# A change to a kernel

A Trainium2 kernel in raw Bass. Each change is traced through the code before it is run; then its result is given, and at the end why.

## The inputs

From the reference program:

~~~python
D_MODEL = 1024
BATCH = 1
SEQ = 1024
DEPTH = 2
DEC_BATCH = 8
DEC_SEQ = 8
PAST_LEN = 4096
PAGE_SIZE = 128
N_MIXERS = 2
N_ATT_LAYERS = (DEPTH + 1) // 2
N_SG_LAYERS = DEPTH // 2
HEAD_DIM = 128
N_HEADS = D_MODEL // HEAD_DIM
N_KV_HEADS = 2
GROUP = N_HEADS // N_KV_HEADS
IDX_HEADS = 4
IDX_DIM = 64
IDX_SCALE = (IDX_DIM ** -0.5) * (IDX_HEADS ** -0.5)
TOPK_MAX = 256
Q_BLOCK = 64
CHUNK = 128
SG_WIDTH = D_MODEL
SG_GROUPS = 8
SG_GROUP_DIM = SG_WIDTH // SG_GROUPS
D_FF = -(-8 * D_MODEL // (3 * 256)) * 256
ATT_SIZES = (N_HEADS * HEAD_DIM, N_KV_HEADS * HEAD_DIM, N_KV_HEADS * HEAD_DIM,
             IDX_HEADS * IDX_DIM, IDX_DIM, IDX_HEADS)
ATT_IN = sum(ATT_SIZES)
ATT_SPLITS = tuple(int(c) for c in np.cumsum(ATT_SIZES)[:-1])
EPS = 1e-6
kernel_name = "dsa_gmlp_hybrid_decode_step"
_drawn_inputs = setup_inputs
def setup_inputs(seed: int = 0) -> dict:
    key = jax.random.key(seed)
    ks = jax.random.split(key, 24)
    n_pages = PAST_LEN // PAGE_SIZE
    n_used = DEC_BATCH * n_pages
    n_pool = n_used + n_used // 4
    f32 = jnp.float32
    def nrm(k, shape, scale=1.0):
        return jax.random.normal(k, shape, f32) * scale
    perm = jax.random.permutation(ks[0], n_pool)
    page_table = perm[:n_used].reshape(DEC_BATCH, n_pages).astype(jnp.int32)
    return {
        "x_prompt": nrm(ks[1], (BATCH, SEQ, D_MODEL)),
        "x_sample": nrm(ks[2], (DEC_BATCH, DEC_SEQ, D_MODEL)),
        "cache_k": nrm(ks[3], (N_ATT_LAYERS, n_pool, PAGE_SIZE, N_KV_HEADS, HEAD_DIM)),
        "cache_v": nrm(ks[4], (N_ATT_LAYERS, n_pool, PAGE_SIZE, N_KV_HEADS, HEAD_DIM)),
        "cache_kidx": nrm(ks[5], (N_ATT_LAYERS, n_pool, PAGE_SIZE, IDX_DIM)),
        "page_table": page_table,
        "norm_mix": 1.0 + nrm(ks[6], (DEPTH, D_MODEL), 0.02),
        "norm_ffn": 1.0 + nrm(ks[7], (DEPTH, D_MODEL), 0.02),
        "att_w_in": nrm(ks[8], (N_ATT_LAYERS, D_MODEL, ATT_IN), D_MODEL ** -0.5),
        "att_q_norm": 1.0 + nrm(ks[9], (N_ATT_LAYERS, HEAD_DIM), 0.02),
        "att_k_norm": 1.0 + nrm(ks[10], (N_ATT_LAYERS, HEAD_DIM), 0.02),
        "att_w_out": nrm(ks[11], (N_ATT_LAYERS, N_HEADS * HEAD_DIM, D_MODEL), (N_HEADS * HEAD_DIM) ** -0.5),
        "sg_w_in": nrm(ks[12], (N_SG_LAYERS, D_MODEL, 2 * SG_WIDTH), D_MODEL ** -0.5),
        "sg_v_norm": 1.0 + nrm(ks[13], (N_SG_LAYERS, SG_WIDTH), 0.02),
        "sg_w_s": nrm(ks[14], (N_SG_LAYERS, SG_GROUPS, CHUNK, CHUNK), CHUNK ** -0.5),
        "sg_b_s": 1.0 + nrm(ks[15], (N_SG_LAYERS, SG_GROUPS, CHUNK), 0.1),
        "sg_w_out": nrm(ks[16], (N_SG_LAYERS, SG_WIDTH, D_MODEL), SG_WIDTH ** -0.5),
        "ffn_w_gu": nrm(ks[17], (DEPTH, D_MODEL, 2 * D_FF), D_MODEL ** -0.5),
        "ffn_w_down": nrm(ks[18], (DEPTH, D_FF, D_MODEL), D_FF ** -0.5),
    }
def setup_inputs(seed=0):
    import zlib
    import numpy as np
    out = dict(_drawn_inputs(seed))
    spreads = {}
    factors = {'norm_ffn': 2.799, 'att_q_norm': 8.0, 'sg_v_norm': 7.514, 'sg_b_s': 3.913}
    for name, (base, spread) in spreads.items():
        noise = np.random.default_rng([zlib.crc32(name.encode()), seed]).standard_normal(out[name].shape)
        drawn = base * np.exp(spread * noise) if base else spread * noise
        out[name] = __import__('jax').numpy.asarray(drawn.astype(out[name].dtype))
    for name, factor in factors.items():
        out[name] = (out[name] * factor).astype(out[name].dtype)
    return out
~~~

## The kernel

This version passes the check below. Parts that the changes do not touch are left out, as marked.

~~~python
from contextlib import ExitStack
import numpy as np
import concourse.bass as bass
from concourse import mybir
F32 = mybir.dt.float32
F32R = mybir.dt.float32r
BF16 = mybir.dt.bfloat16
I32 = mybir.dt.int32
ALU = mybir.AluOpType
ACT = mybir.ActivationFunctionType
AX = mybir.AxisListType
P = 128
D = 1024
KT = D // P
SEQ = 1024
NB, NQ = 8, 8
NS = NB * NQ
TOK = SEQ + NS
PAST, PAGE = 4096, 128
PAGES = PAST // PAGE
POOL = NB * PAGES + NB * PAGES // 4
HD = 128
NH, NKV = 8, 2
GR = NH // NKV
IH, ID = 4, 64
TOPK = 256
DFF = 2816
FT = DFF // P
EPS = 1e-6
ATT_SCALE = HD ** -0.5
IDX_SCALE = (ID ** -0.5) * (IH ** -0.5)
LOWEST = -3.0e38
CHUNKS = ((0, 364), (364, 364), (728, 360))
NC3 = len(CHUNKS)
NTT = SEQ // P + 1
QT, KTILE, VTILE, QITILE, KITILE = 0, 8, 10, 12, 14
NPROJ = 12
KIW = ID + IH
IDX_TILES = 3
QI, KI = 0, 2
SP_TILES = tuple(range(TOPK // P, SEQ // P))
SP_OFF = {i: sum((j + 1) * P for j in SP_TILES if j < i) for i in SP_TILES}
SP_W = sum((j + 1) * P for j in SP_TILES)
MP_OFF = {i: sum((j + 1) * P for j in range(i)) for i in range(SEQ // P)}
MP_W = sum((j + 1) * P for j in range(SEQ // P))
SS_HALF = PAST // 2 + NS
UNITS = 4
GAINS = 5
LATE = 2
FOREGONE = 8
UK = PAST // UNITS // P
ROWS = PAGE // UK
class Scope:
    def __init__(self, nc, name):
        self.nc, self.name, self.ctx, self.sems = nc, name, ExitStack(), []
    def __enter__(self):
        self.ctx.__enter__()
        return self
    def __exit__(self, *a):
        self.ctx.__exit__(*a)
        for s in self.sems:
            self.nc.gpsimd.sem_clear(s)
    def sb(self, name, shape, dtype=F32, side="left"):
        return self.ctx.enter_context(self.nc.sbuf_tensor(f"{self.name}_{name}", shape, dtype, side=side))
    def ps(self, name, shape, dtype=F32):
        return self.ctx.enter_context(self.nc.psum_tensor(f"{self.name}_{name}", shape, dtype))
    def sem(self, name):
        s = self.ctx.enter_context(self.nc.semaphore(f"{self.name}_{name}"))
# ... lines 69 to 75 stand in the diff
    if count > 2:
        with eng.Fori(1, count // 2) as r:
            for s in range(2):
                step(2 * r + s, r, s, False)
class Rstd:
    def __init__(self, S, sums, columns, width, name=""):
        self.sums, self.width = sums, width
        self.mean, self.root, self.y, self.a, self.r = (S.sb(name + n, [P, columns]) for n in
                                                        ("mean", "root", "rinv", "newton", "rstd"))
        self.root_ready, self.link = S.sem(name + "root_ready"), S.sem(name + "rstd_link")
        self.READY = 6
    def scalar(self, nc, act):
        act.wait_ge(self.link, 1)
        nc.scalar.activation(self.root[:, :], self.mean[:, :], ACT.Sqrt).then_inc(self.root_ready, 1)
    def vector(self, nc, dve):
        self.begin(nc, dve)
        self.rest(nc, dve)
    def begin(self, nc, dve):
        nc.vector.tensor_scalar(self.mean[:, :], self.sums, 1.0 / self.width, EPS, ALU.mult, ALU.add).then_inc(self.link, 1)
    def rest(self, nc, dve):
        dve.wait_ge(self.root_ready, 1)
        nc.vector.reciprocal(self.y[:, :], self.root[:, :]).then_inc(self.link, 1)
        dve.wait_ge(self.link, 2)
        nc.vector.tensor_tensor(self.a[:, :], self.y[:, :], self.y[:, :], ALU.mult).then_inc(self.link, 1)
        dve.wait_ge(self.link, 3)
        nc.vector.tensor_tensor(self.a[:, :], self.a[:, :], self.mean[:, :], ALU.mult).then_inc(self.link, 1)
        dve.wait_ge(self.link, 4)
        nc.vector.tensor_scalar(self.a[:, :], self.a[:, :], -0.5, 1.5, ALU.mult, ALU.add).then_inc(self.link, 1)
        dve.wait_ge(self.link, 5)
        nc.vector.tensor_tensor(self.r[:, :], self.a[:, :], self.y[:, :], ALU.mult).then_inc(self.link, 1)
def column_sums(nc, out, squares, ones):
    for t in range(NTT):
        a = min(t * P, TOK - P)
        last = nc.tensor.matmul(out[:, t:t + 1], squares[:, a:a + P], ones[:, 0:1], start=True, stop=True)
    return last
def spread_rows(nc, out, columns, ident):
    for t in range(NTT):
        skip = t * P - min(t * P, TOK - P)
        last = nc.tensor.matmul(out[:, t * P:(t + 1) * P - skip], columns[:, t:t + 1].to_broadcast([P, P]),
                                ident[:, skip:P], start=True, stop=True)
    return last
def squares(norm, nc, act):
    for k in range(KT):
        if k >= 2:
            act.wait_ge(norm.sq_added, max(1, k - 2))
        nc.scalar.activation(norm.sq[k % 2], norm.x(k), ACT.Square).then_inc(norm.sq_ready, 1)
def add_squares(norm, nc, dve):
    dve.wait_ge(norm.sq_ready, 2)
    nc.vector.tensor_tensor(norm.acc, norm.sq[0], norm.sq[1], ALU.add).then_inc(norm.sq_added, 1)
    for k in range(2, KT):
        dve.wait_ge(norm.sq_ready, k + 1)
        dve.wait_ge(norm.sq_added, k - 1)
        nc.vector.tensor_tensor(norm.acc, norm.acc, norm.sq[k % 2], ALU.add).then_inc(norm.sq_added, 1)
class LateNorm:
    PIECES = ((0, 4, 0), (4, 8, 1), (8, NTT, 0))
    def __init__(self, S, x, gain, width, g, tmp, hi, lo, rows=None):
        self.x, self.gain, self.g, self.hi, self.lo = x, gain, g, hi, lo
        self.sq, self.acc = [tmp[:, 0, :], tmp[:, 1, :]], tmp[:, 2, :]
        self.rows = S.sb("rstd_rows", [P, TOK]) if rows is None else rows
        self.spread, self.sums = S.ps("spread", [P, 512]), S.ps("sums", [P, 512])
        self.rstd = Rstd(S, self.sums[:, 0:NTT], NTT, width)
        (self.hi_ready, self.lo_ready, self.sq_ready, self.sq_added, self.sum_ready, self.spread_ready,
         self.rows_ready) = (S.sem(n) for n in ("x_hi_ready", "x_lo_ready", "sq_ready", "sq_added", "sum_ready",
                                                "spread_ready", "rows_ready"))
        self.ROWS = len(self.PIECES)
    def high(self, nc, act):
        for k in range(KT):
            nc.scalar.activation(self.hi[:, k, :], self.x(k), ACT.Copy, scale=self.gain[:, k:k + 1]).then_inc(self.hi_ready, 1)
    def low(self, nc, dve):
        for k in range(KT):
            dve.wait_ge(self.hi_ready, k + 1)
            nc.vector.scalar_tensor_tensor(out=self.lo[:, k, :], in0=self.x(k), scalar=self.gain[:, k:k + 1],
                                           in1=self.hi[:, k, :].bitcast(F32), op0=ALU.mult,
                                           op1=ALU.subtract).then_inc(self.lo_ready, 1)
    def copy_rows(self, nc, act):
        for i, (t0, t1, bank) in enumerate(self.PIECES):
            act.wait_ge(self.spread_ready, i + 1)
            a, b = t0 * P, min(t1 * P, TOK)
            nc.scalar.activation(self.rows[:, a:b], (self.spread, self.sums)[bank][:, 0:b - a], ACT.Copy).then_inc(self.rows_ready, 1)
    def sum_columns(self, nc, pe):
        pe.wait_ge(self.sq_added, KT - 1)
        column_sums(nc, self.sums, self.acc, self.g["ones"]).then_inc(self.sum_ready, 1)
    def spread_out(self, nc, pe):
        pe.wait_ge(self.rstd.link, self.rstd.READY)
        for i, (t0, t1, bank) in enumerate(self.PIECES):
# ... lines 161 to 167 left out
            last.then_inc(self.spread_ready, 1)
# ... lines 169 to 218 left out
        block = S.block()
# ... lines 220 to 331 left out
    R = FT // 2
# ... lines 333 to 352 left out
        block = S.block()
# ... lines 354 to 541 left out
def load_stage(nc, x_prompt, x_sample, gains, x_nat, xT, g, nxt):
    TILES = SEQ // P
    with Scope(nc, "load") as S:
# ... lines 545 to 553 left out
        block = S.block()
# ... lines 555 to 562 left out
        def _(pool):
# ... lines 564 to 567 left out
            for m in (g["ident"], g["identb"]):
                nc.gpsimd.affine_select(out=m[:, :], in_=m[:, :], compare_op=ALU.not_equal, fill=1.0, base=0,
                                        pattern=[[-1, P]], channel_multiplier=1).then_inc(consts, 1)
# ... lines 571 to 620 left out
        block = S.block()
# ... lines 622 to 652 left out
def gate_stage(nc, W, own, nxt, x_parts, weight_tile, uv, gain, v_gain, x, M, w_s, b_s, g):
# ... lines 654 to 657 left out
    with Scope(nc, "sgin") as S:
# ... lines 659 to 670 left out
        block = S.block()
# ... lines 672 to 675 left out
        def _(sp):
            sp.dma_start(M.bias[:, :, :], b_s.unsqueeze(0).to_broadcast([P, KT, P])).then_inc(M.bias_loaded, 16)
            for n in range(2, COUNT):
# ... lines 679 to 681 left out
                if n == KT:
                    sp.wait_ge(small_zero, 1)
                    for b in range(NB):
                        sp.dma_start(M.small_nat[NQ * b:NQ * (b + 1), :, NQ * b:NQ * (b + 1)],
                                     w_s[:, 0:NQ, 0:NQ].rearrange("k t s -> t k s")).then_inc(M.small_loaded, 16)
# ... lines 687 to 805 left out
def mix_stage(nc, uv, x_parts, spare, M, sgv_out, g):
# ... lines 807 to 810 left out
    with Scope(nc, "mix") as S:
# ... lines 812 to 825 left out
        block = S.block()
# ... lines 827 to 834 left out
        def _(pool):
            pool.wait_ge(ws_copied, 2)
            nc.gpsimd.affine_select(out=wsT[:, :, :], in_=wsT[:, :, :], compare_op=ALU.is_ge, fill=0.0, base=0,
                                    pattern=[[0, KT], [1, P]], channel_multiplier=-1).then_inc(ws_masked, 1)
            pool.wait_ge(small_copied, 1)
            nc.gpsimd.affine_select(out=ws_small[:, :, :], in_=ws_small[:, :, :], compare_op=ALU.is_ge, fill=0.0,
                                    base=0, pattern=[[0, KT], [1, NS]], channel_multiplier=-1).then_inc(ws_masked, 1)
# ... lines 842 to 906 left out
        def _(dve):
# ... lines 908 to 917 left out
            for i, (t, h) in enumerate(steps):
# ... lines 919 to 924 left out
                else:
                    by_seq = lambda v: v.rearrange("p q (b t) -> p q b t", b=NB)
                    nc.vector.tensor_tensor(by_seq(s_i), by_seq(mixed_i),
                                            bias[:, 4 * h:4 * h + 4, 0:NQ].unsqueeze(2).to_broadcast([P, 4, NB, NQ]),
# ... lines 929 to 936 left out
    def __init__(self, S, name, sets, level, by_act, by_dve, first=0, hit=None):
# ... lines 938 to 1011 left out
class InWeights:
    ORDER = (KITILE, QITILE, QITILE + 1, KTILE, KTILE + 1) + tuple(range(QT, QT + NH)) + (VTILE, VTILE + 1)
# ... lines 1014 to 1047 left out
def index_stage(nc, W, own, weights, x_parts, rows, xT, x_kept, load_page_table, pt, pt_loaded, unit_row, units, idx, wi_row,
                tmp, gain, g):
    with Scope(nc, "index") as S:
# ... lines 1051 to 1057 left out
        block = S.block()
# ... lines 1059 to 1069 left out
        def _(pool):
            nc.gpsimd.iota(row_in_page[:, :], pattern=[[0, 1]], base=0, channel_multiplier=1).then_inc(iota_ready, 1)
# ... lines 1072 to 1138 left out
def score_stage(nc, idx, wi_row, kidx_outs, units, room, Ss, Sp, prompt_level, g):
# ... lines 1140 to 1144 left out
    with Scope(nc, "sel") as S:
        fresh = room.take(NS)[0:NS, :]
        by_key = room.take(NT * NB * NQ).rearrange("p (t b q) -> p t b q", t=NT, b=NB)
        ki_nat = room.take(NTT * ID).rearrange("p (n d) -> p n d", n=NTT)
        kxT = room.take(2 * 512).rearrange("p (s x) -> p s x", s=2)
        q_pair = room.take(NB * 2 * NQ * IH).rearrange("p (b s q h) -> p b s q h", b=NB, s=2, q=NQ)
        relu = room.low(0, 2 * 512).rearrange("p (s x) -> p s x", s=2)
        weighed = room.low(1024, 2 * UK * NQ * IH).rearrange("p (s t x) -> p s t x", s=2, t=UK)
        w_all = room.low(1536, NS * IH).rearrange("p (b q h) -> p b q h", b=NB, q=NQ)
        w_row = room.low(1792, NS * IH)[0:IH, :].rearrange("p (b q h) -> p b q h", b=NB, q=NQ)
# ... lines 1155 to 1192 left out
        block = S.block()
# ... lines 1194 to 1203 left out
        def _(pool):
# ... lines 1205 to 1209 left out
            nc.gpsimd.affine_select(out=d, in_=d, compare_op=ALU.is_ge, fill=LOWEST, base=0,
                                    pattern=[[-NQ, NB], [-1, NQ]], channel_multiplier=1).then_inc(masked, 1)
            pool.wait_ge(masked, 1)
            nc.gpsimd.affine_select(out=d, in_=d, compare_op=ALU.is_ge, fill=LOWEST, base=NQ - 1,
                                    pattern=[[NQ, NB], [0, NQ]], channel_multiplier=-1).then_inc(masked, 1)
            masks_after = {2: [2], 3: [3], 4: [4], 5: [], 6: [5], 7: [6, 7]}
            for k in range(2, len(units_) // AHEAD):
                pool.wait_ge(turned, AHEAD * (k - 1))
                units.gather(pool, k)
                for i in masks_after[k]:
                    pool.wait_ge(summed, works_to(i))
                    d = Sp[:, SP_OFF[i] + i * P:SP_OFF[i] + (i + 1) * P]
                    nc.gpsimd.affine_select(out=d, in_=d, compare_op=ALU.is_ge, fill=LOWEST, base=0,
                                            pattern=[[-1, P]], channel_multiplier=1)
# ... lines 1224 to 1324 left out
        def _(dve):
# ... lines 1326 to 1342 left out
            def weigh(i):
# ... lines 1344 to 1347 left out
                nc.vector.scalar_tensor_tensor(
                    out=weighed[:, i % 2, :, :], in0=part[i % 2][:, 0:UK * NQ * IH].rearrange("p (t x) -> p t x", t=UK),
                    scalar=0.0, in1=w_all[:, b, :, :].rearrange("p q h -> p (q h)").unsqueeze(1).to_broadcast([P, UK, NQ * IH]),
# ... lines 1351 to 1364 left out
                dve.wait_ge(nat_turned, n + 1)
                nc.vector.tensor_copy(ki_nat[0:rows(n), n, :], tr[n % 2][0:rows(n), 0:ID]).then_inc(i_copied, 1)
                add_head(n)
            dve.wait_ge(w_ready, 1)
            for i in range(len(units_)):
                for s in works_of[i]:
                    add_head(s)
                weigh(i)
                if i:
                    sum_heads(i - 1)
            sum_heads(len(units_) - 1)
class PairRstd:
    LINKS = 6
    def __init__(self, S, sums):
        self.sums, n = sums, 2 * NTT
        self.mean, self.root, self.y, self.a, self.r = (S.sb(f"head_{x}", [P, n]) for x in ("mean", "root", "rinv", "newton",
                                                                                           "rstd"))
        self.link, self.root_ready = S.sem("rstd_link"), S.sem("root_ready")
    def begin(self, nc, dve, p):
        nc.vector.tensor_scalar(self.mean[:, :], self.sums[:, 2 * NTT * p:2 * NTT * (p + 1)], 1.0 / HD, EPS, ALU.mult,
                                ALU.add).then_inc(self.link, 1)
    def scalar(self, nc, act, p):
        act.wait_ge(self.link, self.LINKS * p + 1)
        nc.scalar.activation(self.root[:, :], self.mean[:, :], ACT.Sqrt).then_inc(self.root_ready, 1)
    def rest(self, nc, dve, p):
        at = self.LINKS * p
        dve.wait_ge(self.root_ready, p + 1)
        nc.vector.reciprocal(self.y[:, :], self.root[:, :]).then_inc(self.link, 1)
        dve.wait_ge(self.link, at + 2)
        nc.vector.tensor_tensor(self.a[:, :], self.y[:, :], self.y[:, :], ALU.mult).then_inc(self.link, 1)
        dve.wait_ge(self.link, at + 3)
        nc.vector.tensor_tensor(self.a[:, :], self.a[:, :], self.mean[:, :], ALU.mult).then_inc(self.link, 1)
        dve.wait_ge(self.link, at + 4)
        nc.vector.tensor_scalar(self.a[:, :], self.a[:, :], -0.5, 1.5, ALU.mult, ALU.add).then_inc(self.link, 1)
        dve.wait_ge(self.link, at + 5)
        nc.vector.tensor_tensor(self.r[:, :], self.a[:, :], self.y[:, :], ALU.mult).then_inc(self.link, 1)
def search_stage(nc, proj, q_gain, k_gain, W, weights, x_parts, rows, v_nat, k_outs, Ss, ms, spread, r_kept, ring,
                 Sp, last_level, g):
    k_p, k_s = k_outs
    HEADS = NH + NKV
    COUNT = HEADS + NKV
    order = [KTILE, KTILE + 1] + list(range(QT, QT + NH)) + [VTILE, VTILE + 1]
    ROUNDS = Search.ROUNDS
    BY_ACT = 1152
    late_at = {at: n for n, at in enumerate(range(6, 6 + 3 * FOREGONE, 3))}
    late_end = max(late_at) + 3
    assert late_end < ROUNDS
    GROUPS = ((0, 4), (4, 8), (8, NTT))
    K_AT = {3 * m + c: i for i, (m, c) in enumerate(((5, 0), (6, 0), (6, 1), (6, 2), (7, 0), (8, 0), (8, 1), (8, 2), (9, 0)))}
    R_AT = {3 * m + (1 if m < COUNT - 1 else 0): (m - 3) // 2 for m in range(3, COUNT, 2)}
    V_AT = {3 * COUNT - 2: 0, 3 * COUNT - 1: 1}
    turns = [x for at in range(3 * COUNT) for kind, t in (("k", K_AT), ("r", R_AT), ("v", V_AT)) if at in t for x in ((kind, t[at]),)]
    turn_no = {x: e for e, x in enumerate(turns)}
    tokens = lambda t: P if t < NTT - 1 else NS
    with Scope(nc, "search") as S:
        hit_s, eq_s = S.sb("hit", [P, SS_HALF], BF16), ms
        row_buf = S.sb("row_buf", [P, 2, TOK])
        rT = S.sb("rT", [2 * NTT, P])
        gain = S.sb("gain", [P, 2])
        level, drop = S.sb("level", [P, 1]), S.sb("drop", [P, 1], I32)
        last_sets = [(Sp[:, SP_OFF[i]:SP_OFF[i] + (i + 1) * P], (i + 1) * P) for i in SP_TILES[-LATE:]]
        late = Search(S, "late", last_sets, last_level, (1, 0), (),
                      hit={1: eq_s[:, 0:last_sets[1][1]], 0: hit_s[:, BY_ACT:BY_ACT + last_sets[0][1]]})
        assert last_sets[1][1] <= BY_ACT and BY_ACT + last_sets[0][1] <= SS_HALF
        count, total, at_s, first, keep = (S.sb(n, [P, w]) for n, w in (("count", 4), ("total", 1), ("at_s", 1), ("first", 1),
                                                                         ("keep", 2)))
        k_nat = proj[:, VTILE, 0:2 * NKV * HD].rearrange("p (s x) -> p s x", s=2)
        sq = proj[:, VTILE + 1, :]
        acc = S.ps("acc", [P, 2 * NC3 * 512])
        banks = [acc[:, 512 * i:512 * (i + 1)] for i in range(2 * NC3)]
        small, tr = S.ps("small", [P, 512]), S.ps("tr", [P, 512])
        sums, r_tr = small[:, 0:HEADS * NTT], tr[0:2 * NTT, 0:P]
        R = PairRstd(S, sums)
        products, evacuated, sq_ready, sum_ready = (S.sem(n) for n in ("products", "evacuated", "sq_ready", "sum_ready"))
        r_turned, r_copied, r_stored, normed = (S.sem(n) for n in ("r_turned", "r_copied", "r_stored", "normed"))
        rows_loaded = [S.sem("rows_loaded0"), S.sem("rows_loaded1")]
        k_turned, k_copied, v_turned, v_copied = (S.sem(n) for n in ("k_turned", "k_copied", "v_turned", "v_copied"))
        k_stored = [S.sem("k_stored0"), S.sem("k_stored1")]
        begun, gain_loaded, gain_ready = S.sem("begun"), S.sem("gain_loaded"), S.sem("gain_ready")
        compared, counted, added, swapped, totalled, dropped, leveled = (
            S.sem(n) for n in ("compared", "counted", "added", "swapped", "totalled", "dropped", "leveled"))
        above, at, above_counted, crossed, tail, selected, sp_zero = (
            S.sem(n) for n in ("above", "at", "above_counted", "crossed", "tail", "selected", "sp_zero"))
        block = S.block()
        @block.sync
        def _(sp):
            def k_row(i):
                sp.wait_ge(k_copied, i + 1)
                sp.dma_start(k_p[i * P:(i + 1) * P, :] if i < NTT - 1 else k_s, k_nat[0:tokens(i), i % 2, :]
                             ).then_inc(k_stored[i % 2], 16)
            def r_rows(p):
                sp.wait_ge(r_copied, p + 1)
                sp.dma_start(r_kept[p], rT[:, :]).then_inc(r_stored, 16)
                sp.wait_ge(r_stored, 16 * (p + 1))
                for j in range(2):
                    if p:
                        sp.wait_ge(normed, 2 * p + j - 1)
                    full = r_kept[p, NTT * j:NTT * j + NTT - 1, :].rearrange("t n -> (t n)").unsqueeze(0)
                    part = r_kept[p, NTT * j + NTT - 1, P - NS:P].unsqueeze(0)
                    sp.dma_start(row_buf[:, j, 0:SEQ], full.to_broadcast([P, SEQ])).then_inc(rows_loaded[j], 16)
                    sp.dma_start(row_buf[:, j, SEQ:TOK], part.to_broadcast([P, NS])).then_inc(rows_loaded[j], 16)
            sp.dma_start(gain[:, 0:1], q_gain.unsqueeze(1)).then_inc(gain_loaded, 16)
            sp.dma_start(gain[:, 1:2], k_gain.unsqueeze(1)).then_inc(gain_loaded, 16)
            for m in range(COUNT):
                n = m + IDX_TILES + 2
                if n < COUNT + IDX_TILES:
                    sp.wait_ge(weights.lo_ready, n - 2)
                    weights.load(sp, n)
                for at in range(3 * m, 3 * m + 3):
                    if at in K_AT:
                        k_row(K_AT[at])
                    if at in R_AT:
                        r_rows(R_AT[at])
            for s in range(2):
                sp.wait_ge(k_stored[s], 16 * ((NTT + 1 - s) // 2))
        @block.gpsimd
        def _(pool):
            nc.gpsimd.memset(level[:, :], 0.0).then_inc(begun, 1)
            nc.gpsimd.memset(first[0:64, :], 0.0).then_inc(begun, 1)
            nc.gpsimd.memset(last_level[:, :], 0.0).then_inc(begun, 1)
            nc.gpsimd.memset(spread[:, :, :, :, :, :], 0.0).then_inc(sp_zero, 1)
            pool.wait_ge(sp_zero, 1)
            for pr in range(PAIRS):
                for kh in range(2):
                    d = spread[:, pr, kh, :, :, :]
                    nc.gpsimd.affine_select(out=d, in_=d, compare_op=ALU.not_equal, fill=1.0, base=-(64 * kh + 2 * NQ * pr),
                                            pattern=[[-NQ, 2], [0, NH], [-1, NQ]], channel_multiplier=1)
            pool.wait_ge(products, NC3 * COUNT)
            for u in range(OWN):
                ring.gather(pool, u)
        @block.tensor
        def _(pe):
            copied = {"k": k_copied, "r": r_copied, "v": v_copied}
            def wait_copied(kind, i):
                e = turn_no[kind, i]
                if e:
                    kind, i = turns[e - 1]
                    pe.wait_ge(copied[kind], i + 1)
            def head_sums(h):
                pe.wait_ge(sq_ready, h + 1)
                if h >= 2:
                    pe.wait_ge(R.link, R.LINKS * (h // 2 - 1) + 1)
                column_sums(nc, sums[:, h * NTT:(h + 1) * NTT], sq, g["ones"]).then_inc(sum_ready, 1)
            def turn_r(p):
                pe.wait_ge(R.link, R.LINKS * (p + 1))
                wait_copied("r", p)
                nc.tensor.transpose(r_tr, R.r[:, :], g["ident"][:, :]).then_inc(r_turned, 1)
            def turn_k(i):
                if i == 0:
                    pe.wait_ge(normed, NKV)
                wait_copied("k", i)
                for q in range(NKV):
                    last = nc.tensor.transpose(tr[0:tokens(i), q * HD:(q + 1) * HD], proj[:, KTILE + q, i * P:i * P + tokens(i)],
                                               g["ident"][:, :])
                last.then_inc(k_turned, 1)
            def turn_v(v, gr, bank):
                pe.wait_ge(evacuated, NC3 * (HEADS + v + 1))
                for i, t in enumerate(range(*GROUPS[gr])):
                    last = nc.tensor.transpose(bank[0:tokens(t), i * HD:(i + 1) * HD],
                                               proj[:, VTILE + v, t * P:t * P + tokens(t)], g["ident"][:, :])
                last.then_inc(v_turned, 1)
            for m in range(COUNT):
                s = (m + IDX_TILES) % 2
                pe.wait_ge(weights.lo_ready, m + IDX_TILES)
                for c, (a, w) in enumerate(CHUNKS):
                    if m >= 2:
                        pe.wait_ge(evacuated, NC3 * (m - 2) + c + 1)
                    for k in range(KT):
                        for j, (part, x) in enumerate(W.parts(s)):
                            last = nc.tensor.matmul(banks[NC3 * (m % 2) + c][:, 0:w], part[:, k * P:(k + 1) * P],
                                                    x_parts[x][:, k, a:a + w],
                                                    start=(k == 0 and j == 0), stop=(k == KT - 1 and j == 2))
                    last.then_inc(products, 1)
                    if c == 1 and 1 <= m <= HEADS:
                        head_sums(m - 1)
                    at = 3 * m + c
                    if at in K_AT:
                        turn_k(K_AT[at])
                    if at in R_AT:
                        turn_r(R_AT[at])
                    if at in V_AT:
                        wait_copied("v", V_AT[at])
                        turn_v(0, V_AT[at], tr)
            pe.wait_ge(R.link, R.LINKS * (HEADS // 2 - 1) + 1)
            turn_v(0, 2, small)
            for gr in range(len(GROUPS)):
                turn_v(1, gr, banks[gr])
        @block.scalar
        def _(act):
            def count_hits(n):
                act.wait_ge(compared, n + 1)
                nc.scalar.activation(hit_s[:, 0:BY_ACT], hit_s[:, 0:BY_ACT], ACT.Copy, accum_out=count[:, 0:1]).then_inc(added, 1)
            def swap(n):
                act.wait_ge(added, n + 1)
                act.wait_ge(counted, n + 1)
                for half in range(2):
                    nc.scalar.activation(count[64 * half:64 * half + 64, 2:4], count[64 - 64 * half:128 - 64 * half, 0:2], ACT.Copy
                                         ).then_inc(swapped, 1)
            def square(h):
                act.wait_ge(evacuated, NC3 * (h + 1))
                if h == 0:
                    pass
                else:
                    act.wait_ge(sum_ready, h)
                nc.scalar.activation(sq, proj[:, order[h], :], ACT.Square).then_inc(sq_ready, 1)
            def copy_r(p):
                act.wait_ge(r_turned, p + 1)
                if p:
                    act.wait_ge(r_stored, 16 * p)
                nc.scalar.activation(rT[:, :], r_tr, ACT.Copy).then_inc(r_copied, 1)
# ... lines 1575 to 1724 left out
def prompt_attention_stage(nc, proj, v_nat, Sp, level, mp, last_level, xT, x_kept, v_outs, nxt, g):
    steps = [(i, h) for i in (0, 2, 3) for h in range(NH)]
    steps += [(i, h) for h in range(NH) for i in (1, 4)]
    steps += [(i, h) for i in (5, 6, 7) for h in range(NH)]
    n_steps = len(steps)
    assert n_steps == 64 and sorted(steps) == [(i, h) for i in range(SEQ // P) for h in range(NH)]
# ... lines 1731 to 1738 left out
    with Scope(nc, "patt") as S:
# ... lines 1740 to 1759 left out
        hosts += [starts[1] + j for j in range(2 * NH - 2)]
# ... lines 1761 to 1769 left out
        block = S.block()
# ... lines 1771 to 1914 left out
PAIRS = NB // 2
PAIR_UNITS = 2 * UNITS
VALUES_LATER = 2 * UNITS + 2
def ring_uses():
    uses = [(2 * (UNITS * pr + c) + later, kind, pr, c, half) for kind, later in (("k", 0), ("v", VALUES_LATER))
            for pr in range(PAIRS) for c in range(UNITS) for half in range(2)]
# ... lines 1921 to 1938 left out
def sample_attention_stage(nc, proj, v_nat, ms, spread, ring, Sp, level, mp, g):
    NT = PAST // P + 1
    STEPS = 2 * UNITS
    BANKS = STEPS * PAIRS
# ... lines 1943 to 1961 left out
    for S in range(LAST):
# ... lines 1963 to 1965 left out
    with Scope(nc, "satt") as S:
        qs = S.sb("qs", [P, NB, NKV, GR, NQ])
# ... lines 1968 to 1989 left out
        block = S.block()
# ... lines 1991 to 1999 left out
        def _(pool):
# ... lines 2001 to 2004 left out
            for i in range(2):
                m = mp[:, MP_OFF[i]:MP_OFF[i] + (i + 1) * P]
                nc.gpsimd.affine_select(out=m, in_=m, compare_op=ALU.is_ge, fill=LOWEST, base=i * P,
                                        pattern=[[-1, (i + 1) * P]], channel_multiplier=1)
# ... lines 2009 to 2016 left out
        def _(pe):
            pe.wait_ge(q_ready, NH)
# ... lines 2019 to 2116 left out
            turn_out(PAIRS - 1)
# ... lines 2118 to 2120 left out
        def _(act):
            for h in range(NH):
# ... lines 2123 to 2150 left out
        def _(dve):
# ... lines 2152 to 2194 left out
            def place_out(pr):
                dve.wait_ge(o_turned, pr + 1)
                for half in range(2):
                    b = 2 * pr + half
                    nc.vector.tensor_copy(proj[:, QT:QT + NH, SEQ + NQ * b:SEQ + NQ * (b + 1)],
                                          o_tr[:, 64 * half:64 * half + 64].rearrange("p (h q) -> p h q", h=NH)).then_inc(done, 1)
# ... lines 2201 to 2224 left out
            scale_out(PAIRS - 1)
            place_out(PAIRS - 1)
def trunk(nc, a, o):
    with Scope(nc, "trunk") as T, nc.allow_non_contiguous_dma(reason="a few small vectors and 8 x 8 blocks"):
# ... lines 2229 to 2235 left out
        r_kept = nc.dram_tensor("r_kept", ((NH + NKV) // 2, 2 * NTT, P), F32, kind="Internal").ap()
        def parts(S, side="left"):
# ... lines 2238 to 2253 left out
        with Scope(nc, "att") as A:
# ... lines 2255 to 2274 left out
            with Scope(nc, "masks") as C:
# ... lines 2276 to 2278 left out
                spread = C.sb("spread", [P, PAIRS, 2, 2, NH, NQ], BF16)
# ... lines 2280 to 2319 left out
OUTS = {
    "y_prompt": (1, SEQ, D), "y_sample": (NB, NQ, D), "k_prompt": (1, 1, SEQ, NKV, HD), "v_prompt": (1, 1, SEQ, NKV, HD),
    "kidx_prompt": (1, 1, SEQ, ID), "k_sample": (1, NB, NQ, NKV, HD), "v_sample": (1, NB, NQ, NKV, HD),
    "kidx_sample": (1, NB, NQ, ID), "sgv_sample": (1, NB, NQ, D),
# ... lines 2324 to 2335 left out
~~~

## The check

Each version is built for the chip and then run in the instruction-level simulator with its race detector on. The run must end, and the outputs must be finite and agree with the reference within bounds. A version can fail by a data race, a semaphore race, a deadlock, NaN or inf, wrong values, a read of memory that it has not written, or a refusal by the build. The simulator fills memory that was never written with NaN and refuses most reads of bytes that still belong to an earlier tile.

## Change 1, to the kernel above

~~~diff
--- before.py
+++ after.py
@@ -69,7 +69,7 @@
         self.sems.append(s)
         return s
     def block(self):
-        return self.ctx.enter_context(self.nc.Block())
+        return self.ctx.enter_context(self.nc.Block(no_gpsimd_drain=True))
 def in_pairs(eng, count, step):
     for s in range(2):
         step(s, 0, s, True)
~~~

### Trace

1. The diff has one hunk. `Scope.block` changes from `self.nc.Block()` to `self.nc.Block(no_gpsimd_drain=True)`. Every stage opens its block through this method, so every block end is touched. No buffer, bank, shape, index or semaphore value changes. What goes is the wait for the Pool engine to go idle at block end. The other engines' drains and the meeting point of the engines are not named by the flag.

2. Which Pool instructions did that drain cover? Those whose completion nobody else waits on. In load, both `affine_select`s carry `.then_inc(consts, 1)`. In index, the `iota` carries `iota_ready`. In mix, both masks carry `ws_masked`. These have a counter for their readers, though the readers' waits are partly left out.

3. In the printed lines, unsignalled instructions remain in three places: score's masks on `Sp`, search's `affine_select`s on `spread`, and sample attention's masks on `mp`. Each is followed to its next reader.

4. Score: `masks_after = {2: [2], 3: [3], 4: [4], 5: [], 6: [5], 7: [6, 7]}`. At k=2 the gather is followed by mask 2; at k=4 by mask 4; at k=7 by masks 6 and 7, and no increment follows in the printed Pool body. Can search read `Sp` tiles 6 and 7 while those masks run? `late` takes `SP_TILES[-LATE:]`, which is tiles 6 and 7, so the bytes are the same.

5. The next Pool work in search is `memset(level...).then_inc(begun, 1)`, then `first[0:64]`, then `last_level`, each adding to `begun`. `level` and `last_level` are the inputs of the threshold searches. The Trainium skill on GPSIMD says each core takes instruction N+1 only after its own share of N, and completion needs all eight cores. The `level` memset is declared over P partitions, so its completion implies every core has ended its share of masks 6 and 7. A reader waiting for `begun` at its full value therefore comes after the masks. The wait itself sits in omitted lines 1575 to 1724, but a comparison against a memset level needs it in any case. The late comparison starts only at round 6.

6. Does Pool itself meet stale bytes across blocks? The GPSIMD warning concerns a Pool instruction reading partitions written by another core. `affine_select` on `d` reads and writes the same partitions, and `memset` reads nothing. Score's double mask on one region has `pool.wait_ge(masked, 1)` between; `spread` has `pool.wait_ge(sp_zero, 1)`. Neither depends on the block end.

7. Search: for `pr` 0 to 3 and `kh` 0 and 1, eight `affine_select`s write `spread` without a signal. Then `pool.wait_ge(products, NC3 * COUNT)` waits for 3·12 = 36, the end of all projections, and `ring.gather(pool, u)` follows. The gathers are issued from Pool, whose Q7 cores write the descriptors after their earlier instructions. `spread` is read in sample attention, whose products also need gathered keys. Descriptor generation involves a pair of cores, so this is weaker than step 5: the skill does not say that a gather's completion covers the other six cores. In time, the masks lie far ahead of the 36th product.

8. Sample attention: masks on `mp` for i=0 (128 columns) and i=1 (256 columns) are unsignalled, with lines 2009 to 2016 of the Pool body after them left out. The reader is another stage, if prompt attention follows; that order is in omitted lines of `trunk`. The printed text neither shows nor excludes a later signalled Pool instruction.

9. Semaphores: `Scope.__exit__` issues `nc.gpsimd.sem_clear(s)` after the block. Could a late Pool increment land after its clear? `sp_zero` reaches 1 and Pool waits for it. `masked` is waited by Pool at 1; its second increment has the later masks and gathers behind it. The last `begun` increment precedes `sp_zero`, which Pool waits on. Increments by other engines stay under their own drains and the meeting of engines. Gather completions belong to `units` and `ring`, whose consumers wait for the data.

10. Freed memory: could Pool still write a buffer of a closed scope? `first` and `level` are written at search's start and ordered by step 9. `Sp`, `spread` and `mp` are passed in from outside the scope. No printed unsignalled Pool write targets scope-local space.

11. Weighing: no certain fault appears. The riskiest access is the read of `Sp` tiles 6 and 7 after score's last masks, closed by the full-width memset with `.then_inc(begun, 1)`. The residual risk is a data race on `Sp`, `spread` or `mp`, should the detector count none of these later Pool completions. The forecast is a pass with considerable doubt.

Verdict before the run: it passes the check (chance of passing: 60 in 100).

### Result

The version failed with a data race.

~~~text
RaceCondition: Single-core race (core 0)
READ(masks_spread) without proper synchronization with prior op WRITE(masks_spread) which is Pool instruction #60, but this READ is only synchronized with Pool instructions through #59.
Prior Instruction I-2083 :  PL TensorScalarAffineSelect out=[dt.bfloat16@masks_spread_set:[[1024, 128], [1, 128]]] in=[R[Pool_val_1065353216_2084], dt.bfloat16@masks_spread_set:[[1024, 128], [1, 128]]] base=0 pattern=[[-8, 2], [0, 8], [-1, 8]] channel_multiplier=1 compare_op=AluOpType.not_equal fill_value=nan 
Current Instruction I-4453 :  PE Matmult out=[dt.float32@satt_sc0_set:[[512, 128], [1, 512]]] in=[dt.bfloat16@masks_ms_set:[[2112, 128], [1, 512]], dt.bfloat16@masks_spread_set:[[1024, 128], [1, 128]]] start_tensor_calc=True stop_tensor_calc=False tile_size=(128, 128) tile_position=(0, 0) 
~~~

## Trying a fix

The PE matmul I-4453 into `satt_sc0` reads `spread` with no ordering after Pool instruction #60, affine select I-2083, which is known finished only through #59. The eight selects in `search_stage` carry no increment: `sp_zero` counts only the memset, and the wait on `products` counts PE work. Pool can reach the block end with a select still running. `no_gpsimd_drain=True` removed the drain that covered it; step 7 names the gap but leans on time. A repair can make Pool wait for its selects' completions before the block end, which then orders every later reader and keeps the flag. The same slip stands at the two `mp` masks in `sample_attention_stage`; they get their own counter. Score's masks precede the signalled memset of `level`, as step 5 says.

~~~diff
--- before.py
+++ after.py
@@ -1489,5 +1489,6 @@
                     d = spread[:, pr, kh, :, :, :]
                     nc.gpsimd.affine_select(out=d, in_=d, compare_op=ALU.not_equal, fill=1.0, base=-(64 * kh + 2 * NQ * pr),
-                                            pattern=[[-NQ, 2], [0, NH], [-1, NQ]], channel_multiplier=1)
+                                            pattern=[[-NQ, 2], [0, NH], [-1, NQ]], channel_multiplier=1).then_inc(sp_zero, 1)
+            pool.wait_ge(sp_zero, 1 + 2 * PAIRS)
             pool.wait_ge(products, NC3 * COUNT)
             for u in range(OWN):
@@ -1966,4 +1967,5 @@
     with Scope(nc, "satt") as S:
         qs = S.sb("qs", [P, NB, NKV, GR, NQ])
+        mp_masked = S.sem("mp_masked")
         KT_ = S.sb("KT", [P, 2, 4, 512])
         prob = S.sb("prob", [P, 2, PAST + NS])
@@ -2006,5 +2008,6 @@
                 m = mp[:, MP_OFF[i]:MP_OFF[i] + (i + 1) * P]
                 nc.gpsimd.affine_select(out=m, in_=m, compare_op=ALU.is_ge, fill=LOWEST, base=i * P,
-                                        pattern=[[-1, (i + 1) * P]], channel_multiplier=1)
+                                        pattern=[[-1, (i + 1) * P]], channel_multiplier=1).then_inc(mp_masked, 1)
+                pool.wait_ge(mp_masked, i + 1)
             for u in range(RING, len(ring.uses)):
                 kind, pr, c, half = ring.uses[u - RING]
~~~

The memset and eight selects bring `sp_zero` to 9, which is `1 + 2 * PAIRS`, so Pool leaves search only after #60. The added increments follow Pool's wait for 1 and do not race with it. The `mp` waits for 1 and 2 are met by the masks just issued. One more semaphore is needed, a small risk. The larger one is an unsignalled Pool write in a left-out line that this first fault hid. A pass is likely. Chance of passing: 80 in 100.

The patched version passed the check.

The pass confirms that the eight increments and the wait for 9 close the reported race with `no_gpsimd_drain=True` kept; the patched version was not run on a chip. This cures the fault. Pool now waits for its masks before the gathers, and after each `mp` mask. A wait by Pool inside search is one repair, not the only one: the reader may instead be ordered after a completion that covers the selects. The `mp` hunk was not tested alone, and code between those masks and their readers is left out, so a race there is not proven. By its `base=0`, #60 is the first of the eight selects; the wait for 9 covers all of them.

## Why change 1 failed

The rule that decides is the checker's: a read must be synchronized through the number of the last write that it depends on. Engines meeting at a block end do not make issued Pool work complete; before the change the Pool drain did that for these masks.

On a chip the GPSIMD page of the Trainium skill ties completion to the semaphore, so the hazard is real in principle. Whether the masks could still be unfinished at the read is not settled.

The trace in hindsight. Step 7 reached the right lines and misjudged them. It noted that `spread` is written "without a signal", then leaned on the gathers and on "In time, the masks lie far ahead of the 36th product". Elapsed time is no order. Asking which wait covers the last mask would have shown that, in the printed search block, only the removed drain did.

Step 11 then wrote "no certain fault appears", which the race on `spread` refutes, named `Sp` tiles 6 and 7 the riskiest access and left `spread` among the residual risks. Step 9 has a similar weakness for the second `masked` increment: masks and gathers issued behind it do not by themselves prove that it landed.

Step 5's argument about the full-width memset is not contradicted. The patched version keeps the flag in every block, leaves score's masks as they were and passes, so the check found no race on `Sp`. Whether `mp` raced in the failing version stays open, since its masks gained waits in the same patch.

To carry over. When a change drops the Pool drain at block end, list every Pool compute read and write and find, for each, a completion wait on it or on a later Pool compute instruction, or an explicit Pool drain, before another engine next makes a conflicting use of those bytes; for a gather, find a wait on its own completion semaphore. A wait on another engine's counter counts only where that engine's increment is itself ordered after the Pool write's completion. Issued gathers and elapsed time do not count.
